# Two-layer conditioned trunk: gated FFNs with delta-rule and attention mixing

A Trainium2 kernel in Tile, and a series of changes to it. Each change is traced through the code, then its result is given.

The kernel keeps the residual stream in eight SBUF tiles `h` and streams weight units through the four `wr` slots. `w_split` turns each unit into high and low `F32R` parts, and TensorE accumulates three products of these parts into PSUM banks. Every few matmuls `tick` advances generator lanes for the delta rule, attention and post-processing, and also the sums that turn the conditioning vector into modulation columns in `mod`. Most intermediates share the 75 slots of tag `big`, which are taken in code order and freed after the last access. Tracked dependencies on tiles and slots order the engines and DMA queues.

## The inputs

The reference program's inputs, by name, type and shape:

~~~text
x: float32 [1, 512, 1024]
c: float32 [1, 1024]
ada_w: float32 [2, 1024, 9216]
ada_b: float32 [2, 9216]
ln_ffn1: float32 [2, 1024]
ln_mix: float32 [2, 1024]
ln_ffn2: float32 [2, 1024]
ffn1_wg: float32 [2, 1024, 2816]
ffn1_wu: float32 [2, 1024, 2816]
ffn1_wd: float32 [2, 2816, 1024]
w_in: float32 [2, 1024, 8464]
conv_w: float32 [2, 4, 3072]
a_log: float32 [2, 8]
dt_bias: float32 [2, 8]
dn_norm: float32 [2, 128]
w_a: float32 [2, 1024, 1024]
w_b: float32 [2, 768, 1024]
w_o: float32 [2, 1024, 1024]
ffn2_wg: float32 [2, 1024, 2816]
ffn2_wu: float32 [2, 1024, 2816]
ffn2_wd: float32 [2, 2816, 1024]
final_norm: float32 [1024]
~~~

## The kernel

This version passes the check below. Parts that the changes do not touch are left out, as marked.

~~~python
import math
from contextlib import ExitStack
import concourse.bass as bass
import concourse.tile as tile
from concourse import mybir
from concourse._compat import with_exitstack
F32 = mybir.dt.float32
F32R = mybir.dt.float32r
I32 = mybir.dt.int32
AF = mybir.ActivationFunctionType
OP = mybir.AluOpType
AX = mybir.AxisListType
PSUM = bass.MemoryType.PSUM
DRAM = bass.MemoryType.DRAM
L = 2
D = 1024
S = 512
NF = 8
FF = 22
NT = 4
DH = 8
EPS = 1e-6
SUMS, SPREAD = 24, 50
NBIG = 75
CHUNKS = ((0, 8), (8, 16), (16, 22))
T_BA = 32
T_DA = 33
T_GA = 51
T_GB = 59
MIX = ([("head", i) for i in range(4)] + [("pair", 0), ("pair", 1), ("head", 4), ("pair", 2), ("head", 5),
                                          ("pair", 3), ("head", 6), ("pair", 4), ("head", 7), ("pair", 5)])
def ffn_order():
    seq = []
    gu = list(range(FF))
    nxt = 0
    for ci, (lo, hi) in enumerate(CHUNKS):
        ahead = min(hi + 1, FF)
        while nxt < ahead:
            seq.append(("gu", gu[nxt]))
            nxt += 1
        seq.append(("down", ci))
    return seq
@with_exitstack
def trunk(ctx: ExitStack, tc: tile.TileContext, x, c, ada_w, ada_b, ln, w_gu, w_dn, w_in, conv_w,
# ... lines 45 to 47 left out
    const = ctx.enter_context(tc.tile_pool(name="const", bufs=1))
    wp = ctx.enter_context(tc.tile_pool(name="wp", bufs=1))
    bigp = ctx.enter_context(tc.tile_pool(name="bigp", bufs=NBIG))
    dnp = ctx.enter_context(tc.tile_pool(name="dnp", bufs=1))
    sp = ctx.enter_context(tc.tile_pool(name="sp", bufs=2))
    psp = ctx.enter_context(tc.tile_pool(name="psp", bufs=8, space=PSUM))
    drp = ctx.enter_context(tc.tile_pool(name="drp", bufs=2, space=DRAM))
    uid = [0]
    def nm(s):
        uid[0] += 1
        return f"{s}_{uid[0]}"
    def big(s, shape=(128, 512), dt=F32):
        return bigp.tile(list(shape), dt, name=nm(s), tag="big")
    def bank(s, shape=(128, 512)):
        return psp.tile(list(shape), F32, name=nm(s), tag="ps")
    def small(s, shape, dt=F32, bufs=2):
        return sp.tile(list(shape), dt, name=nm(s), tag=s, bufs=bufs)
    V, A, P, T = nc.vector, nc.scalar, nc.gpsimd, nc.tensor
    cm = const.tile([128, 4, 128], F32, name="cm")
    triu, after, ident, onesm = (cm[:, i, :] for i in range(4))
    caT = [big("ca") for i in range(2)]
    h = [big("h") for k in range(NF)]
    lnt = const.tile([128, 3 * L, NF], F32, name="lnt")
    fin = const.tile([128, NF], F32, name="fin")
    adab = const.tile([128, L, 72], F32, name="adab")
    mod = const.tile([128, L, 72], F32, name="mod")
    acc2 = const.tile([128, L, 72, 2], F32, name="acc2")
    cw = const.tile([128, L, 24, 4], F32, name="cw")
    dnn = const.tile([128, L], F32, name="dnn")
    alog = const.tile([128, L, DH], F32, name="alog")
    dtb = const.tile([128, L, DH], F32, name="dtb")
    for i in range(2):
        nc.sync.dma_start(out=caT[i], in_=bass.AP(tensor=c.tensor, offset=c.offset + 512 * i,
                                                  ap=[[0, 128], [1, 512]]))
    for k in range(NF):
        nc.sync.dma_start(out=h[k], in_=x[k])
    for t_, s_ in ((cm, cmask), (adab, ada_b), (lnt, ln), (fin, final_norm), (cw, conv_w), (dnn, dn_norm)):
        nc.scalar.dma_start(out=t_, in_=s_)
    for t_, s_ in ((alog, a_log), (dtb, dt_bias)):
        nc.scalar.dma_start(out=t_, in_=bass.AP(tensor=s_.tensor, offset=s_.offset,
                                                ap=[[0, 128], [DH, L], [1, DH]]))
    lanes = {"post": [], "dn0": [], "dn1": [], "at": []}
    def step(lane):
        q = lanes[lane]
        i = 0
        while i < len(q):
            if q[i][1] > 1:
                q[i][1] -= 1
            else:
                try:
                    q[i][1] = next(q[i][0]) or 1
                except StopIteration:
                    q.pop(i)
                    continue
            if lane != "post":
                return
            i += 1
    def run(lane, gen):
        lanes[lane].append([gen, 1])
    def tick():
        for n in lanes:
            step(n)
        ada_tick()
    def drain(*names):
        while any(lanes[n] for n in names):
            for n in lanes:
                step(n)
# ... lines 115 to 143 left out
    NRAW = 4
    st = {"load": 0, "split": 0, "use": 0, "ahead": 3}
    raws, splits = {}, {}
    def w_load():
        n = st["load"]
        if n >= len(units):
            return
        key, src, nk = units[n]
        r = wp.tile([128, nk, 128], F32, name=nm("wr"), tag="wr", bufs=NRAW)
        nc.sync.dma_start(out=r, in_=src.rearrange("p (k c) -> p k c", c=128))
        raws[n] = r
        st["load"] += 1
    def w_split():
        n = st["split"]
        while st["load"] <= n:
            w_load()
        nk = units[n][2]
        r = raws.pop(n)
        parts = []
        for k0 in range(0, nk, 4):
            m = min(4, nk - k0)
            wh, wl = big("wh", (128, m, 128), F32R), big("wl", (128, m, 128), F32R)
            A.activation(out=wh, in_=r[:, k0:k0 + m], func=AF.Copy)
            V.tensor_tensor(out=wl, in0=r[:, k0:k0 + m], in1=wh.bitcast(F32), op=OP.subtract)
            parts.append((wh, wl))
        splits[n] = [(parts[k // 4][0][:, k % 4, :], parts[k // 4][1][:, k % 4, :]) for k in range(nk)]
        st["split"] += 1
        w_load()
    def w_get(key, ahead=None):
        n = st["use"]
        ahead = st["ahead"] if ahead is None else ahead
        assert units[n][0] == key, (units[n][0], key)
        while st["split"] <= min(n + ahead, len(units) - 1):
            w_split()
        st["use"] += 1
        return splits.pop(n)
    Q = 4
    def mm_list(lst):
        for i, (ps, lhsT, rhs, start, stop) in enumerate(lst):
            T.matmul(ps, lhsT=lhsT, rhs=rhs, start=start, stop=stop)
            if i % Q == Q - 1:
                tick()
    def passes(w, xs, ks, sl=slice(0, S)):
        return ([(w[k][0], xs[k][0][:, sl]) for k in ks] + [(w[k][1], xs[k][0][:, sl]) for k in ks]
                + [(w[k][0], xs[k][1][:, sl]) for k in ks])
    def dense(key, xs):
        w = w_get(key)
        ps = bank("mm")
        lst = passes(w, xs, range(len(xs)))
        mm_list([(ps, a, b, i == 0, i == len(lst) - 1) for i, (a, b) in enumerate(lst)])
        return ps
    def dense_late(keys, xs):
        ws = [w_get(k_) for k_ in keys]
        pss = [bank("mm") for _ in keys]
        n = len(xs) - 1
        for w, ps in zip(ws, pss):
            lst = passes(w, xs, range(n))
            mm_list([(ps, a, b, i == 0, False) for i, (a, b) in enumerate(lst)])
        for w, ps in zip(ws, pss):
            lst = passes(w, xs, [n])
            mm_list([(ps, a, b, False, i == 2) for i, (a, b) in enumerate(lst)])
        return pss
    ada_seq = []
    for l in range(L):
# ... lines 208 to 213 left out
                cols += [8 * (g + 1) + k, 8 * g + k]
            cols += list(range(8 * (g + 2), 8 * (g + 3)))
        ada_seq += [(l, c_, i) for c_ in cols for i in range(2)]
    ada = {"pos": 0, "load": 0, "cnt": 0, "rate": 0.0, "stop": len(ada_seq)}
    ada_raw = {}
    NADA = 4
    def ada_load():
        n = ada["load"]
        if n < len(ada_seq):
            l, col, i = ada_seq[n]
            r = big("ad")
            nc.sync.dma_start(out=r, in_=ada_w[l, col][:, 512 * i:512 * i + 512])
            ada_raw[n] = r
            ada["load"] += 1
    def ada_step(split=False):
        n = ada["pos"]
        while ada["load"] < min(n + (NADA if ada["rate"] > 0 else 1), ada["stop"]):
            ada_load()
        l, col, i = ada_seq[n]
        r = ada_raw.pop(n)
        acc = acc2[:, l, col, i:i + 1]
        if split:
            P.tensor_tensor(out=r, in0=r, in1=caT[i], op=OP.mult)
            A.activation(out=r, in_=r, func=AF.Copy, scale=0.5, accum_out=acc)
        else:
            V.scalar_tensor_tensor(out=r, in0=r, scalar=0.5, in1=caT[i], op0=OP.mult, op1=OP.mult,
                                   accum_out=acc)
        ada["pos"] += 1
    def ada_tick():
        if ada["rate"] <= 0 or ada["pos"] >= ada["stop"]:
            return
        ada["cnt"] += ada["rate"]
        while ada["cnt"] >= 1 and ada["pos"] < ada["stop"]:
            ada["cnt"] -= 1
            ada_step()
    def ada_need(l, g):
        sl = slice(8 * g, 8 * g + 8)
        last = max(i for i, (l_, c_, _) in enumerate(ada_seq) if l_ == l and sl.start <= c_ < sl.stop)
        while ada["pos"] <= last:
            ada_step()
        m = mod[:, l, sl]
        V.tensor_tensor(out=m, in0=acc2[:, l, sl, 0], in1=acc2[:, l, sl, 1], op=OP.add)
        V.tensor_tensor(out=m, in0=m, in1=adab[:, l, sl], op=OP.add)
        return m
    def rsqrt_ops(E, v, n, s, iters=3):
        y = small(s + "y", [128, n])
        yi = small(s + "i", [128, n], I32)
        vh = small(s + "h", [128, n])
        a = small(s + "a", [128, n])
        E.tensor_scalar(out=yi, in0=v.bitcast(I32), scalar1=-0.5, scalar2=float(0x5F3759DF),
                        op0=OP.mult, op1=OP.add)
        yield y
        E.tensor_scalar(out=vh, in0=v, scalar1=-0.5, scalar2=None, op0=OP.mult)
        yield y
        cur = yi.bitcast(F32)
        for _ in range(iters):
            E.tensor_tensor(out=a, in0=cur, in1=cur, op=OP.mult)
            yield y
            E.tensor_tensor(out=a, in0=a, in1=vh, op=OP.mult)
            yield y
            if E is P:
                E.tensor_scalar(out=a, in0=a, scalar1=1.5, scalar2=None, op0=OP.add)
                yield y
                E.tensor_tensor(out=y, in0=a, in1=cur, op=OP.mult)
            else:
                E.scalar_tensor_tensor(out=y, in0=a, scalar=1.5, in1=cur, op0=OP.add, op1=OP.mult)
            yield y
            cur = y
    def rsqrt_small(E, v, n, s):
        for y in rsqrt_ops(E, v, n, s):
            pass
        return y
    nacc = {}
    HALF = [slice(0, 256), slice(256, 512)]
    def norm_sq(k, sl=slice(0, S)):
        if k == 0:
            nacc["t"] = big("acc")
        sq = nacc["t"] if k == 0 else big("sq")
        A.activation(out=sq[:, sl], in_=h[k][:, sl], func=AF.Square)
        def add():
            if k:
                V.tensor_tensor(out=nacc["t"][:, sl], in0=nacc["t"][:, sl], in1=sq[:, sl], op=OP.add)
        return add
    def norm_acc(k):
        norm_sq(k)()
    class Norm:
        def __init__(self, t0, n):
            self.t0, self.n, self.acc = t0, n, nacc["t"]
        def sums(self):
            self.ps = bank("ns")
            self.b = self.ps[:, :128 * self.n] if self.n < NT else bank("nb")
            c0 = 128 * self.n if self.n < NT else 0
            for i in range(self.n):
                t = self.t0 + i
                T.matmul(self.ps[:, c0 + i:c0 + i + 1], lhsT=self.acc[:, 128 * t:128 * t + 128],
                         rhs=onesm[:, 0:1], start=True, stop=True)
            self.src = self.ps[:, c0:c0 + self.n]
        def newton(self):
            v = small("nv", [128, self.n])
            V.tensor_scalar(out=v, in0=self.src, scalar1=1.0 / D, scalar2=EPS, op0=OP.mult, op1=OP.add)
            yield
            it = rsqrt_ops(V, v, self.n, "nr")
            for y in it:
                self.r = y
                yield
        def spread(self):
            for i in range(self.n):
                T.matmul(self.b[:, 128 * i:128 * i + 128], lhsT=self.r[:, i:i + 1].to_broadcast([128, 128]),
                         rhs=ident, start=True, stop=True)
    def gains(l, i):
        sh, sc = ada_need(l, 3 * i), ada_need(l, 3 * i + 1)
        G = small("G", [128, NF], bufs=4)
        V.scalar_tensor_tensor(out=G, in0=sc, scalar=1.0, in1=lnt[:, 3 * l + i, :], op0=OP.add, op1=OP.mult)
        return G, sh
    def u_ops(k, u, sl, b, G, sh):
        n = sl.stop - sl.start
        y1, y = big("y1"), big("y")
        V.tensor_tensor(out=y1[:, :n], in0=h[k][:, sl], in1=b, op=OP.mult)
        A.activation(out=u[0][:, sl], in_=y1[:, :n], func=AF.Identity, scale=G, bias=sh)
        P.tensor_scalar(out=y[:, :n], in0=y1[:, :n], scalar1=G, scalar2=sh, op0=OP.mult, op1=OP.add)
        def low():
            V.tensor_tensor(out=u[1][:, sl], in0=y[:, :n], in1=u[0][:, sl].bitcast(F32), op=OP.subtract)
        return low
    def pull(gen, n=1):
        for _ in range(n):
            next(gen, None)
    def tail(keys, xs, gt, nxt):
# ... lines 341 to 345 left out
        def mms(j, hf):
            lst = passes(ws[j], xs, range(nk), HALF[hf])
            return [(pss[j][:, HALF[hf]], a, b, i == 0, i == len(lst) - 1) for i, (a, b) in enumerate(lst)]
        def upd(j, hf):
            o, sl = o0 + j, HALF[hf]
            V.scalar_tensor_tensor(out=h[o][:, sl], in0=pss[j][:, sl], scalar=gt[:, o:o + 1], in1=h[o][:, sl],
                                   op0=OP.mult, op1=OP.add)
            return norm_sq(o, sl)
# ... lines 354 to 389 left out
        def first(k, hf):
            for w, p in zip(nws, pn):
                for part in range(2):
                    T.matmul(p[:, HALF[hf]], lhsT=w[k][part], rhs=us[k][0][:, HALF[hf]],
                             start=k == 0 and part == 0, stop=False)
        def late(hf):
            return [(p[:, HALF[hf]], w[k][0], us[k][1][:, HALF[hf]], False, k == NF - 1)
                    for w, p in zip(nws, pn) for k in range(NF)]
        def uo(k, hf):
            return u_ops(k, us[k], HALF[hf], (n0, n1)[hf].b, G[:, k:k + 1], sh[:, k:k + 1])
# ... lines 400 to 418 left out
        low()
        pull(g1, 20)
        lt = late(0)
        mm_list(lt[:8])
        n1.spread()
        low = None
        for k in range(NF):
            nlow = uo(k, 1)
            if low:
                low()
            low = nlow
            mm_list(lt[8 + 3 * k:11 + 3 * k])
        low()
        while st["split"] < st["use"] + 3:
            w_split()
        for k in range(NF):
            first(k, 1)
        mm_list(late(1))
        return us, pn
    def start(l, keys):
        join = {0: 2, 1: 2, 2: 1, 3: 1}
        for k in range(2):
            for _ in range(4):
                ada_load()
        w_load()
        w_load()
        one = small("one", [128, NF], bufs=1)
        for k in range(NF):
            norm_acc(k)
        V.tensor_scalar(out=one, in0=adab[:, l, 8:16], scalar1=1.0, scalar2=None, op0=OP.add)
        ws, us = [], []
        pss = [bank("mm") for _ in keys]
        def pieces(k):
            for i in range(4):
                ada_step(split=i % 2 == 1)
        pieces(0)
        nm_ = Norm(0, NT)
        nm_.sums()
        pull(nm_.newton(), 20)
        nm_.spread()
        low = None
        for k in range(NF):
            if k + 2 < NF:
                for _ in range(4):
                    ada_load()
            if k + 1 < NF:
                pieces(k + 1)
            for _ in range(join.get(k, 0)):
                ws.append(w_get(keys[len(ws)], ahead=0))
            sh, G = mod[:, l, k:k + 1], small("G", [128, 1], bufs=4)
            V.tensor_scalar(out=G, in0=acc2[:, l, 8 + k, 0:1], scalar1=acc2[:, l, 8 + k, 1:2],
                            scalar2=one[:, k:k + 1], op0=OP.add, op1=OP.add)
            V.tensor_scalar(out=sh, in0=acc2[:, l, k, 0:1], scalar1=acc2[:, l, k, 1:2],
                            scalar2=adab[:, l, k:k + 1], op0=OP.add, op1=OP.add)
            V.tensor_tensor(out=G, in0=G, in1=lnt[:, 3 * l, k:k + 1], op=OP.mult)
            us.append((big("uh", dt=F32R), big("ul", dt=F32R)))
            nlow = u_ops(k, us[k], slice(0, S), nm_.b, G, sh)
            if low:
                low()
            low = nlow
            old = len(ws) - join.get(k, 0)
            for j, w in enumerate(ws):
                for q in range(k if j < old else 0, k + 1):
                    for part in range(2):
                        T.matmul(pss[j], lhsT=w[q][part], rhs=us[q][0], start=q == 0 and part == 0, stop=False)
        low()
        w_load()
        w_load()
        while st["split"] < st["use"] + 3:
            w_split()
        for w, ps in zip(ws, pss):
            mm_list([(ps, w[k][0], us[k][1], False, k == NF - 1) for k in range(NF)])
        return us, pss
    def split(y, s):
        hi, lo = big(s + "h", dt=F32R), big(s + "l", dt=F32R)
        A.activation(out=hi, in_=y, func=AF.Copy)
        V.tensor_tensor(out=lo, in0=y, in1=hi.bitcast(F32), op=OP.subtract)
        return hi, lo
    def ffn(l, f, us, pss, nxt):
        act = {}
        st["ahead"] = 3
        ada["rate"] = 0.34
        ada["stop"] = 144 if (l, f) == (0, 0) else len(ada_seq)
        seq = ffn_order()
        gt = None
        for kind, i in seq:
            if kind == "gu":
                pg = pss.pop(0) if pss else dense(("gu", l, f, i, 0), us)
                t = big("t")
                A.activation(out=t, in_=pg, func=AF.Tanh, scale=0.5)
                g2 = big("g2")
                V.scalar_tensor_tensor(out=g2, in0=t, scalar=1.0, in1=pg, op0=OP.add, op1=OP.mult)
                pu = pss.pop(0) if pss else dense(("gu", l, f, i, 1), us)
                y = big("ay")
                V.tensor_tensor(out=y, in0=g2, in1=pu, op=OP.mult)
                act[i] = split(y, "a")
            else:
                if gt is None:
                    g_ = ada_need(l, 6 * f + 2)
                    gt = small("gt", [128, NF])
                    V.tensor_scalar(out=gt, in0=g_, scalar1=0.25, scalar2=None, op0=OP.mult)
                lo, hi = CHUNKS[i]
                xs = [act.pop(j) for j in range(lo, hi)]
                last = i == len(CHUNKS) - 1
                st["ahead"] = 4 if last else 3
                o = 0
                while o < (NF - 3 if last else NF):
                    if last and o:
                        st["ahead"] = 3 + o
                    if last and o == 0:
                        pd = dense_late([("dn", l, f, i, q) for q in range(3)], xs)
                    else:
                        pd = [dense(("dn", l, f, i, o), xs)]
                    for p in pd:
                        V.scalar_tensor_tensor(out=h[o], in0=p, scalar=gt[:, o:o + 1], in1=h[o],
                                               op0=OP.mult, op1=OP.add)
                        if last:
                            norm_acc(o)
                        o += 1
        ada["rate"] = 0.0
        return tail([("dn", l, f, i, q) for q in range(NF - 3, NF)], xs, gt, nxt)
    def mixer(l, us, pss, nxt):
        hd = {}
        sc = {}
        def g_chain(pba):
            ba = big("ba")
            A.activation(out=ba, in_=pba, func=AF.Copy)
            yield 2
            pt = bank("bat", [128, NT, 16])
            for t in range(NT):
                T.transpose(pt[:, t, :], ba[:16, 128 * t:128 * t + 128], ident[:16, :16])
            yield
            eb = small("eb", [128, NT, DH])
            A.activation(out=eb, in_=pt[:, :, :DH], func=AF.Exp, scale=-1.0)
            xa = small("xa", [128, NT, DH])
            V.tensor_tensor(out=xa, in0=pt[:, :, DH:], in1=dtb[:, l:l + 1, :].to_broadcast([128, NT, DH]),
                            op=OP.add)
            na = small("na", [128, NT, DH])
            V.scalar_tensor_tensor(out=na, in0=xa, scalar=-1.0, in1=xa, op0=OP.mult, op1=OP.min)
            ea = small("ea", [128, DH])
            A.activation(out=ea, in_=alog[:, l, :], func=AF.Exp)
            en = small("en", [128, NT, DH])
            A.activation(out=en, in_=na, func=AF.Exp)
            V.tensor_scalar(out=eb, in0=eb, scalar1=1.0, scalar2=None, op0=OP.add)
            beta = small("beta", [128, NT, DH])
            V.reciprocal(out=beta, in_=eb)
            yield 2
            dn_ = small("dn_", [128, NT, DH])
            V.tensor_scalar(out=dn_, in0=en, scalar1=2.0, scalar2=None, op0=OP.add)
            V.reciprocal(out=dn_, in_=dn_)
            V.tensor_tensor(out=en, in0=en, in1=dn_, op=OP.mult)
            V.tensor_tensor(out=dn_, in0=en, in1=en, op=OP.mult)
            p = small("pl", [128, NT, DH])
            V.tensor_scalar(out=p, in0=dn_, scalar1=2.0 / 15, scalar2=None, op0=OP.mult)
            for n in (13, 11, 9, 7, 5, 3):
                V.scalar_tensor_tensor(out=p, in0=p, scalar=2.0 / n, in1=dn_, op0=OP.add, op1=OP.mult)
            V.scalar_tensor_tensor(out=p, in0=p, scalar=2.0, in1=en, op0=OP.add, op1=OP.mult)
            V.scalar_tensor_tensor(out=p, in0=xa, scalar=0.0, in1=p, op0=OP.max, op1=OP.add)
            g = small("g", [128, NT, DH])
            V.scalar_tensor_tensor(out=g, in0=p, scalar=-1.0, in1=ea[:, None, :].to_broadcast([128, NT, DH]),
                                   op0=OP.mult, op1=OP.mult)
            yield 4
            pg = bank("gs", [128, 3, NT, DH])
            for i, m in enumerate((triu, after, onesm)):
                T.matmul(pg[:, i], lhsT=m, rhs=g, start=True, stop=True)
            yield
            ex = small("ex", [128, 3, NT, DH])
            A.activation(out=ex, in_=pg, func=AF.Exp)
            neg = small("neg", [128, NT, DH])
            V.tensor_scalar(out=neg, in0=ex[:, 0], scalar1=-1.0, scalar2=None, op0=OP.mult)
            sc.update(beta=beta, g=g, eg=ex[:, 0], ed=ex[:, 1], el=ex[:, 2], neg=neg)
        def qkv(kind, hh, ps):
            base = {"q": 0, "k": 8, "v": 16}[kind]
            w = cw[:, l, base + hh, :]
            y = big("cy")
            A.activation(out=y, in_=ps, func=AF.Copy, scale=w[:, 3:4])
            yield
            for j in range(1, 4):
# ... lines 597 to 599 left out
            t = big("ct")
            A.activation(out=t, in_=y, func=AF.Tanh, scale=0.5)
            yield 2
            s = big("cs" + kind)
# ... lines 604 to 610 left out
        def head_prep(hh, MT, i, ds_m):
            while ("v", hh) not in hd or "neg" not in sc or (hh >= 4 and "inv" not in hd):
                yield
            kT, qT, vT, sqq = hd["k", hh], hd["q", hh], hd["v", hh], hd.pop(("sqq", hh))
            pk = bank("pk", [128, NT, 128])
            for t in range(NT):
                T.transpose(pk[:, t, :], kT[:, 128 * t:128 * t + 128], ident)
            gu = big("gu", (128, NT, 128))
            P.tensor_tensor(out=gu, in0=triu[:, None, :].to_broadcast([128, NT, 128]),
                            in1=sc["g"][:, :, hh:hh + 1].to_broadcast([128, NT, 128]), op=OP.mult)
            yield 2
            sqk = big("sqk", (128, NT, 128))
            A.activation(out=sqk, in_=pk, func=AF.Square)
            kt = big("kt", (128, NT, 128))
            A.activation(out=kt, in_=pk, func=AF.Copy)
            ss = small("ss", [128, 2 * NT])
            V.tensor_reduce(out=ss[:, :NT], in_=sqk, axis=AX.X, op=OP.add)
            pq = bank("pq")
            for t in range(NT):
                T.matmul(pq[:, t:t + 1], lhsT=sqq[:, 128 * t:128 * t + 128], rhs=onesm[:, 0:1],
                         start=True, stop=True)
            yield 2
            V.tensor_copy(out=ss[:, NT:], in_=pq[:, :NT])
            pd = bank("pd", [128, NT, 128])
            T.matmul(pd, lhsT=after, rhs=gu, start=True, stop=True)
            P.tensor_scalar(out=ss, in0=ss, scalar1=4 * EPS, scalar2=None, op0=OP.add)
            r = rsqrt_small(P, ss, 2 * NT, "hr")
            cc = small("cc", [128, NT])
            P.tensor_tensor(out=cc, in0=r[:, :NT], in1=r[:, :NT], op=OP.mult)
            P.tensor_tensor(out=cc, in0=cc, in1=sc["beta"][:, :, hh], op=OP.mult)
            ced = small("ced", [128, NT])
            P.tensor_tensor(out=ced, in0=cc, in1=sc["ed"][:, :, hh], op=OP.mult)
# ... lines 643 to 649 left out
            E = big("E", (128, NT, 128))
# ... lines 651 to 681 left out
        def inverse(MT, X, W, ds_m, second):
            while second and "scan" not in hd:
                yield
            bt = dnp.tile([64, 32, 32], F32, name=nm("bt"), tag="bt")
            R = dnp.tile([64, 32, 32], F32, name=nm("R"), tag="R")
            nc.sync.dma_start(out=bt.rearrange("p j i -> p (j i)"),
                                in_=ds_m.rearrange("b g j i -> (b g) (j i)"))
            P.memset(R, 0.0)
            P.memset(R.rearrange("p j i -> p (j i)")[:, 0:1024:33], 1.0)
            P.memset(W, 0.0)
            P.memset(X, 0.0)
            yield 8
            for j in range(31):
                n, m = 31 - j, j + 1
                tmp = dnp.tile([64, 256], F32, name=nm("tmp"), tag="tmp")
                tv = tmp[:, :n * m].rearrange("p (a b) -> p a b", b=m)
                V.tensor_tensor(out=tv, in0=bt[:, j, j + 1:].unsqueeze(2).to_broadcast([64, n, m]),
                                in1=R[:, j:j + 1, :m].to_broadcast([64, n, m]), op=OP.mult)
                V.tensor_tensor(out=R[:, j + 1:, :m], in0=R[:, j + 1:, :m], in1=tv, op=OP.subtract)
                yield
            RT = dnp.tile([64, 32, 32], F32, name=nm("RT"), tag="bt")
            V.tensor_copy(out=RT, in_=R.rearrange("p j i -> p i j"))
            yield 4
            dss = []
            for src in (R, RT):
                ds_ = drp.tile([4, 16, 32, 32], F32, name=nm("ds"), tag="ds2")
                nc.sync.dma_start(out=ds_.rearrange("b g j i -> (b g) (j i)"),
                                  in_=src.rearrange("p j i -> p (j i)"))
                dss.append(ds_)
            yield 3
            for ds_, dst, wide in zip(dss, (X, W), (False, True)):
                for b in range(4):
                    c0 = 32 * b if wide else 32 * (b % 2)
                    nc.sync.dma_start(out=dst[32 * b:32 * b + 32, :, c0:c0 + 32],
                                        in_=ds_[b].rearrange("g j i -> j g i"))
            yield 8
# ... lines 718 to 723 left out
            Y = big("Y", (128, 16, 32))
# ... lines 725 to 744 left out
            for q in range(2):
# ... lines 746 to 752 left out
                Y = big("Y2", (128, 8, 64))
# ... lines 754 to 768 left out
        def scan(heads, W):
            st_ = None
            n = len(heads)
            for t in range(NT):
                tt = slice(128 * t, 128 * t + 128)
                if t:
# ... lines 775 to 778 left out
                    R = big("R", (128, 4, 128))
                    for i, hh in enumerate(heads):
                        V.scalar_tensor_tensor(out=R[:, i, :], in0=p1[:, i, :], scalar=sc["neg"][:, t, hh:hh + 1],
                                               in1=hd["vt", hh][:, t, :], op0=OP.mult, op1=OP.add)
                    po = bank("po", [128, 4, 128])
                    for i, hh in enumerate(heads):
                        T.matmul(po[:, i, :], lhsT=hd["q", hh][:, tt], rhs=st_[:, i, :], start=True, stop=True)
                    yield 2
                pw = bank("pw", [128, 4, 128])
                for i, hh in enumerate(heads):
                    T.matmul(pw[:, i, :], lhsT=W[:, 4 * i + t, :],
                             rhs=R[:, i, :] if t else hd["vt", hh][:, t, :], start=True, stop=True)
                if t:
                    o = big("o", (128, 4, 128))
                    for i, hh in enumerate(heads):
                        A.activation(out=o[:, i, :], in_=po[:, i, :], func=AF.Copy,
                                     scale=sc["eg"][:, t, hh:hh + 1])
                yield 2
                w = big("w", (128, 4, 128))
                A.activation(out=w, in_=pw, func=AF.Copy)
                yield 2
                if t < NT - 1:
                    pst = bank("pst", [128, 4, 128])
                    for i, hh in enumerate(heads):
                        T.matmul(pst[:, i, :], lhsT=hd["kt", hh][:, t, :], rhs=w[:, i, :], start=True, stop=True)
                    yield
                    new = big("st", (128, 4, 128))
                    if t == 0:
                        A.activation(out=new, in_=pst, func=AF.Copy)
                    else:
                        for i, hh in enumerate(heads):
                            V.scalar_tensor_tensor(out=new[:, i, :], in0=st_[:, i, :],
                                                   scalar=sc["el"][:, t, hh:hh + 1], in1=pst[:, i, :],
                                                   op0=OP.mult, op1=OP.add)
                    st_ = new
                po2 = bank("po2", [128, 4, 128])
                for i, hh in enumerate(heads):
                    T.matmul(po2[:, i, :], lhsT=hd["qk", hh][:, t, :], rhs=w[:, i, :], start=True, stop=True)
                yield 2
                if t:
                    V.tensor_tensor(out=o, in0=o, in1=po2, op=OP.add)
                else:
                    o = big("o", (128, 4, 128))
                    A.activation(out=o, in_=po2, func=AF.Copy)
                hd["o", heads[0], t] = o
                sq = big("osq", (128, 4, 128))
                A.activation(out=sq, in_=o, func=AF.Square)
                if t == 0:
                    hd["ss", heads[0]] = small("oss", [128, 4, NT])
                V.tensor_reduce(out=hd["ss", heads[0]][:, :, t], in_=sq, axis=AX.X, op=OP.add)
                if t == NT - 1:
                    hd["scan"] = True
            yield
            h0 = heads[0]
            rq = small("rqs", [128, 4, NT])
            for i, hh in enumerate(heads):
                P.tensor_copy(out=rq[:, i, :], in_=hd["rq", hh])
            ss = hd["ss", h0]
            P.tensor_tensor(out=ss, in0=ss, in1=rq, op=OP.mult)
            P.tensor_tensor(out=ss, in0=ss, in1=rq, op=OP.mult)
            P.tensor_scalar(out=ss, in0=ss, scalar1=1.0 / 128, scalar2=EPS, op0=OP.mult, op1=OP.add)
            r = rsqrt_small(P, ss.rearrange("p a b -> p (a b)"), 16, "or")
            ro = small("ro", [128, 4, NT])
            P.tensor_tensor(out=ro, in0=r.rearrange("p (a b) -> p a b", b=NT), in1=rq, op=OP.mult)
            yield 5
            for t in range(NT):
                o = hd["o", h0, t]
                V.tensor_tensor(out=o, in0=o, in1=ro[:, :, t:t + 1].to_broadcast([128, 4, 128]), op=OP.mult)
                if h0 == 0:
                    yield 3
                    od = drp.tile([128, 4, 128], F32, name=nm("od"), tag="od", bufs=4)
                    nc.sync.dma_start(out=od, in_=o)
                    hd["o", h0, t] = od
                yield
        def post(heads):
            if heads[0] == 0:
                for t in range(NT):
                    o = big("o", (128, 4, 128))
                    nc.sync.dma_start(out=o, in_=hd["o", 0, t])
                    hd["o", 0, t] = o
                yield 10
            for i, hh in enumerate(heads):
                pt = bank("pt", [128, NT, 128])
                for t in range(NT):
# ... lines 863 to 869 left out
        def attn():
            items = [(p, qt, a) for p in range(6) for qt in range(NT) for a in range(2)]
            N = len(items)
            pr, it = {}, {}
            for i in range(N + 5):
                if 4 <= i < N + 4:
                    x = it[i - 4]
                    x["PT"] = big("PT", (128, NT, 128))
                    n_ = items[i - 4][1] + 1
                    A.activation(out=x["PT"][:, :n_, :], in_=x["pT"][:, :n_, :], func=AF.Copy)
                if 1 <= i < N + 1:
                    p, qt, a = items[i - 1]
                    x, n = it[i - 1], (qt + 1) * 128
                    ps, sn, mx = x["s"], big("sn"), small("mx", [128, 1])
                    V.tensor_tensor_reduce(out=sn[:, :n], in0=ps[:, :n], in1=pr[p]["al"][a][:, 512 - n:],
                                           op0=OP.add, op1=OP.min, scale=-0.125, scalar=3.0e38, accum_out=mx)
                    ls, rl = small("ls", [128, 1]), small("rl", [128, 1])
                    A.activation(out=sn[:, :n], in_=sn[:, :n], func=AF.Exp, scale=-1.0, bias=mx, accum_out=ls)
                    V.reciprocal(out=rl, in_=ls)
                    V.tensor_scalar(out=sn[:, :n], in0=sn[:, :n], scalar1=rl, scalar2=None, op0=OP.mult)
                    x["sn"] = sn
                yield
                if 3 <= i < N + 3:
                    p, qt, a = items[i - 3]
                    x = it[i - 3]
                    x["pT"] = bank("aT", [128, NT, 128])
                    for kt in range(qt + 1):
                        T.transpose(x["pT"][:, kt, :], x["sn"][:, kt * 128:kt * 128 + 128], ident)
                yield
                if 5 <= i < N + 5:
                    p, qt, a = items[i - 5]
                    x, r = it.pop(i - 5), pr[p]
                    if (qt, a) == (0, 0):
                        r["ob"] = bank("ob")
                    for kt in range(qt + 1):
                        T.matmul(r["ob"][64 * a:64 * a + 64, qt * 128:qt * 128 + 128],
                                 lhsT=r["v"][:, kt, 64 * a:64 * a + 64], rhs=x["PT"][:, kt, :],
                                 start=kt == 0, stop=kt == qt)
                    if (qt, a) == (NT - 1, 1):
                        o_ = big("ob")
                        A.activation(out=o_, in_=r["ob"], func=AF.Copy)
                        hd["ob", p] = o_
                if i < N:
                    p, qt, a = items[i]
                    if (qt, a) == (0, 0):
                        while ("av", p) not in hd:
                            yield
                        r = pr[p] = {"al": []}
                        r["al"] = hd["al", p]
                        pv = bank("pav", [128, NT, 128])
                        for t in range(NT):
                            T.transpose(pv[:, t, :], hd["av", p][:, 128 * t:128 * t + 128], ident)
                        r["v"] = big("avt", (128, NT, 128))
                        A.activation(out=r["v"], in_=pv, func=AF.Copy)
                    n = (qt + 1) * 128
                    ps = bank("as")
                    T.matmul(ps[:, :n], lhsT=hd["aq", p][64 * a:64 * a + 64, qt * 128:n],
                             rhs=hd["ak", p][64 * a:64 * a + 64, :n], start=True, stop=True)
                    it[i] = {"s": ps}
                yield
# ... lines 930 to 933 left out
        hs = drp.tile([NF, 128, S], F32, name=nm("hs"), tag="hs")
# ... lines 935 to 937 left out
        for kind, i in MIX:
            if kind == "head":
                if i % 4 == 0:
                    grp = dict(MT=dnp.tile([128, 16, 128], F32, name=nm("MT"), tag="MT"),
                               X=dnp.tile([128, 16, 64], F32, name=nm("X"), tag="X"),
                               W=dnp.tile([128, 16, 128], F32, name=nm("W"), tag="W"),
                               ds=drp.tile([4, 16, 32, 32], F32, name=nm("dsm"), tag="dsm"))
# ... lines 945 to 949 left out
                if i % 4 == 3:
                    run(lane, inverse(grp["MT"], grp["X"], grp["W"], grp["ds"], i > 4))
                    run(lane, scan(list(range(i - 3, i + 1)), grp["W"]))
            else:
                hd["al", i] = []
                for a_ in range(2):
                    b_ = big("al")
                    nc.sync.dma_start(out=b_, in_=alibi[2 * i + a_])
                    hd["al", i].append(b_)
                for b, kd in enumerate(("aq", "ak", "av")):
                    ps = dense(("in", l, T_DA + 6 * b + i), us)
                    s = big(kd)
                    A.activation(out=s, in_=ps, func=AF.Copy)
                    hd[kd, i] = s
                if i == 0:
                    run("at", attn())
        sg = []
        for o in range(8):
            ps = dense(("in", l, T_GB + o), us)
            t = big("sg")
            A.activation(out=t, in_=ps, func=AF.Tanh, scale=0.5)
            sg.append(t)
        drain("at")
        obs = [split(hd["ob", p], "ob") for p in range(6)]
        for o in range(8):
            ps = dense(("b", l, o), obs)
            V.scalar_tensor_tensor(out=sg[o], in0=sg[o], scalar=1.0, in1=ps, op0=OP.add, op1=OP.mult)
        for o in range(8):
            ps = dense(("in", l, 24 + o), us)
            t = big("zt")
            A.activation(out=t, in_=ps, func=AF.Tanh, scale=0.5)
            V.scalar_tensor_tensor(out=t, in0=t, scalar=1.0, in1=ps, op0=OP.add, op1=OP.mult)
            hd["z", o] = t
# ... lines 983 to 985 left out
        for o in range(8):
            ps = dense(("in", l, T_GA + o), us)
            t = big("ga")
            A.activation(out=t, in_=ps, func=AF.Tanh, scale=0.5)
            ga.append(t)
        drain("dn0", "dn1")
# ... lines 992 to 1026 left out
def kernel(x, c, ada_w, ada_b, ln_ffn1, ln_mix, ln_ffn2, ffn1_wg, ffn1_wu, ffn1_wd, w_in, conv_w,
# ... lines 1028 to 1035 left out
    def cols(w):
        l_, k_, m_ = w.shape
        return np.ascontiguousarray(
            w.reshape(l_, k_ // 128, 128, m_ // 128, 128).transpose(0, 3, 2, 1, 4)).reshape(
                l_, m_ // 128, 128, k_)
    def per_part(v):
        v = np.asarray(v)
        v = v.reshape(v.shape[:-1] + (v.shape[-1] // 128, 128))
        return np.ascontiguousarray(np.moveaxis(v, -1, 0))
# ... lines 1045 to 1079 left out
    for name, a in arrays.items():
        a = np.ascontiguousarray(a)
        feed[f"in_{name}_dram"] = a
        args.append(nc.dram_tensor(f"in_{name}_dram", a.shape, mybir.dt.from_np(a.dtype), kind="ExternalInput").ap())
    args.append(nc.dram_tensor("out_0_dram", (NF, 128, S), F32, kind="ExternalOutput").ap())
# ... lines 1085 to 1093 left out
~~~

## The check

Each version is built for the chip and then run in the instruction-level simulator with its race detector on. The run must end, and the outputs must be finite and agree with the reference within bounds. A version can fail by a data race (a PSUM bank conflict among them), a semaphore race, a deadlock, NaN or inf, wrong values, a read of memory that it has not written, or a refusal by the build. The simulator fills memory that was never written with NaN and refuses most reads of bytes that still belong to an earlier tile. Tile gives a tile its slot at its first write; tiles of one tag take their slots in the order in which the code first writes them, while other ready work may be reordered; a deadlock over slots is found when the kernel is built.

## Change 1, to the kernel above

~~~diff
--- before.py
+++ after.py
@@ -695,9 +695,9 @@
                 n, m = 31 - j, j + 1
                 tmp = dnp.tile([64, 256], F32, name=nm("tmp"), tag="tmp")
                 tv = tmp[:, :n * m].rearrange("p (a b) -> p a b", b=m)
-                V.tensor_tensor(out=tv, in0=bt[:, j, j + 1:].unsqueeze(2).to_broadcast([64, n, m]),
+                P.tensor_tensor(out=tv, in0=bt[:, j, j + 1:].unsqueeze(2).to_broadcast([64, n, m]),
                                 in1=R[:, j:j + 1, :m].to_broadcast([64, n, m]), op=OP.mult)
-                V.tensor_tensor(out=R[:, j + 1:, :m], in0=R[:, j + 1:, :m], in1=tv, op=OP.subtract)
+                P.tensor_tensor(out=R[:, j + 1:, :m], in0=R[:, j + 1:, :m], in1=tv, op=OP.subtract)
                 yield
             RT = dnp.tile([64, 32, 32], F32, name=nm("RT"), tag="bt")
             V.tensor_copy(out=RT, in_=R.rearrange("p j i -> p i j"))
~~~

The two tensor_tensor instructions in each of the 31 steps of inverse, the product into tmp and the subtraction from R, move from the vector engine to gpsimd. Two things are to be checked: whether each step's accesses to R and the single tmp slot stay ordered on gpsimd, and whether RT takes the slot of bt only after the last gpsimd read of bt.

In step `j` the first instruction reads `bt[:, j, j + 1:]` and `R[:, j:j + 1, :m]` and writes `tv`; the second reads `tv` and rewrites `R[:, j + 1:, :m]` element by element. Row p of every operand lies on the same partition. The Trainium skill's GPSIMD Engine Reference says consecutive Pool instructions do not hold the cores together, but core k serves partitions 16k to 16k+15 of each, so of `R` and `tmp` a core reads only rows it wrote. `n + m` is 32, so `tv` needs at most 16 × 16 = 256 elements, the width of `tmp`. The next `tmp` takes the one slot after the subtraction that read the previous one. The steps stay ordered.

`RT` has `tag="bt"` in a pool with `bufs=1`, and its first write is the `V.tensor_copy` coded after all 31 steps. The last read of `bt` is `bt[:, 30, 31:]`, so the slot passes on only after that gpsimd read. The same copy reads `R`, so it also waits for step 30's subtraction. No tile, tag or order of first writes changes.

Verdict: it passes the check.

Result: the version passed the check.

## Change 2, to the kernel above

~~~diff
--- before.py
+++ after.py
@@ -253,7 +253,7 @@
             ada_step()
         m = mod[:, l, sl]
         V.tensor_tensor(out=m, in0=acc2[:, l, sl, 0], in1=acc2[:, l, sl, 1], op=OP.add)
-        V.tensor_tensor(out=m, in0=m, in1=adab[:, l, sl], op=OP.add)
+        V.scalar_tensor_tensor(out=m, in0=m, scalar=0.5, in1=adab[:, l, sl], op0=OP.mult, op1=OP.add)
         return m
     def rsqrt_ops(E, v, n, s, iters=3):
         y = small(s + "y", [128, n])
~~~

In ada_need, the addition of adab to m becomes a scalar_tensor_tensor that first multiplies m by 0.5. Two things are to be checked: whether the sums in acc2 reach ada_need with the factor 0.5 still to be applied, and whether the columns of mod that start computes directly from acc2 carry the same scaling as those from ada_need.

`ada_step` has two paths into `acc2`. The vector path accumulates with `scalar=0.5` and `op0=OP.mult`. The split path multiplies by `caT[i]` on gpsimd and then accumulates with `func=AF.Copy, scale=0.5`. Both columns `acc2[:, l, col, 0]` and `acc2[:, l, col, 1]` therefore already carry the factor 0.5. `ada_need` adds the two and now multiplies their sum by 0.5 again before it adds `adab`. The conditioning term is left with a factor of 0.25 of the raw products, which is half of what it should be.

`start` reads `acc2` without `ada_need`: `sh` is the two sums plus `adab`, and `G` is the two sums plus `one`, times `lnt`. These columns, 0 to 15 of the starting layer, keep the single factor. Columns from `ada_need` feed `sh` and `sc` in `gains` and `gt` in `ffn`, so later shifts, gains and residual gates all use a different scale.

Each wrong `gt` scales the updates of `h`, and the error passes through every following block. Nothing is out of order, and the outputs are finite but wrong.

Verdict: it gives wrong values.

Result: the version gave wrong values.

~~~text
output 0 (1, 512, 1024): relative error 6.239e-01 (under 2e-2 is asked for); farthest at (0, 479, 655): 14.336044311523438 for -1.3648706674575806
~~~

## Change 3, to the kernel above

~~~diff
--- before.py
+++ after.py
@@ -6,6 +6,7 @@
 from concourse._compat import with_exitstack
 F32 = mybir.dt.float32
 F32R = mybir.dt.float32r
+BF = mybir.dt.bfloat16
 I32 = mybir.dt.int32
 AF = mybir.ActivationFunctionType
 OP = mybir.AluOpType
@@ -82,9 +83,9 @@
     for k in range(NF):
         nc.sync.dma_start(out=h[k], in_=x[k])
     for t_, s_ in ((cm, cmask), (adab, ada_b), (lnt, ln), (fin, final_norm), (cw, conv_w), (dnn, dn_norm)):
-        nc.scalar.dma_start(out=t_, in_=s_)
+        nc.gpsimd.dma_start(out=t_, in_=s_)
     for t_, s_ in ((alog, a_log), (dtb, dt_bias)):
-        nc.scalar.dma_start(out=t_, in_=bass.AP(tensor=s_.tensor, offset=s_.offset,
+        nc.gpsimd.dma_start(out=t_, in_=bass.AP(tensor=s_.tensor, offset=s_.offset,
                                                 ap=[[0, 128], [DH, L], [1, DH]]))
     lanes = {"post": [], "dn0": [], "dn1": [], "at": []}
     def step(lane):
@@ -217,27 +218,23 @@
     ada = {"pos": 0, "load": 0, "cnt": 0, "rate": 0.0, "stop": len(ada_seq)}
     ada_raw = {}
     NADA = 4
-    def ada_load():
+    def ada_load(q):
         n = ada["load"]
         if n < len(ada_seq):
             l, col, i = ada_seq[n]
             r = big("ad")
-            nc.sync.dma_start(out=r, in_=ada_w[l, col][:, 512 * i:512 * i + 512])
+            q.dma_start(out=r, in_=ada_w[l, col][:, 512 * i:512 * i + 512])
             ada_raw[n] = r
             ada["load"] += 1
-    def ada_step(split=False):
+    def ada_step():
         n = ada["pos"]
         while ada["load"] < min(n + (NADA if ada["rate"] > 0 else 1), ada["stop"]):
-            ada_load()
+            ada_load(nc.sync)
         l, col, i = ada_seq[n]
         r = ada_raw.pop(n)
-        acc = acc2[:, l, col, i:i + 1]
-        if split:
-            P.tensor_tensor(out=r, in0=r, in1=caT[i], op=OP.mult)
-            A.activation(out=r, in_=r, func=AF.Copy, scale=0.5, accum_out=acc)
-        else:
-            V.scalar_tensor_tensor(out=r, in0=r, scalar=0.5, in1=caT[i], op0=OP.mult, op1=OP.mult,
-                                   accum_out=acc)
+        j = small("junk", [128, 512], BF, bufs=1)
+        V.scalar_tensor_tensor(out=j, in0=r, scalar=1.0, in1=caT[i], op0=OP.mult, op1=OP.mult,
+                               accum_out=acc2[:, l, col, i:i + 1])
         ada["pos"] += 1
     def ada_tick():
         if ada["rate"] <= 0 or ada["pos"] >= ada["stop"]:
@@ -246,14 +243,14 @@
         while ada["cnt"] >= 1 and ada["pos"] < ada["stop"]:
             ada["cnt"] -= 1
             ada_step()
-    def ada_need(l, g):
-        sl = slice(8 * g, 8 * g + 8)
+    def ada_need(l, g, k=None):
+        sl = slice(8 * g, 8 * g + 8) if k is None else slice(8 * g + k, 8 * g + k + 1)
         last = max(i for i, (l_, c_, _) in enumerate(ada_seq) if l_ == l and sl.start <= c_ < sl.stop)
         while ada["pos"] <= last:
             ada_step()
         m = mod[:, l, sl]
         V.tensor_tensor(out=m, in0=acc2[:, l, sl, 0], in1=acc2[:, l, sl, 1], op=OP.add)
-        V.tensor_tensor(out=m, in0=m, in1=adab[:, l, sl], op=OP.add)
+        V.scalar_tensor_tensor(out=m, in0=m, scalar=0.5, in1=adab[:, l, sl], op0=OP.mult, op1=OP.add)
         return m
     def rsqrt_ops(E, v, n, s, iters=3):
         y = small(s + "y", [128, n])
@@ -437,55 +434,30 @@
         return us, pn
     def start(l, keys):
         join = {0: 2, 1: 2, 2: 1, 3: 1}
-        for k in range(2):
-            for _ in range(4):
-                ada_load()
-        w_load()
-        w_load()
-        one = small("one", [128, NF], bufs=1)
         for k in range(NF):
             norm_acc(k)
-        V.tensor_scalar(out=one, in0=adab[:, l, 8:16], scalar1=1.0, scalar2=None, op0=OP.add)
         ws, us = [], []
         pss = [bank("mm") for _ in keys]
-        def pieces(k):
-            for i in range(4):
-                ada_step(split=i % 2 == 1)
-        pieces(0)
-        nm_ = Norm(0, NT)
-        nm_.sums()
-        pull(nm_.newton(), 20)
-        nm_.spread()
-        low = None
         for k in range(NF):
-            if k + 2 < NF:
-                for _ in range(4):
-                    ada_load()
-            if k + 1 < NF:
-                pieces(k + 1)
+            for _ in range(4):
+                ada_load(nc.sync)
             for _ in range(join.get(k, 0)):
                 ws.append(w_get(keys[len(ws)], ahead=0))
-            sh, G = mod[:, l, k:k + 1], small("G", [128, 1], bufs=4)
-            V.tensor_scalar(out=G, in0=acc2[:, l, 8 + k, 0:1], scalar1=acc2[:, l, 8 + k, 1:2],
-                            scalar2=one[:, k:k + 1], op0=OP.add, op1=OP.add)
-            V.tensor_scalar(out=sh, in0=acc2[:, l, k, 0:1], scalar1=acc2[:, l, k, 1:2],
-                            scalar2=adab[:, l, k:k + 1], op0=OP.add, op1=OP.add)
-            V.tensor_tensor(out=G, in0=G, in1=lnt[:, 3 * l, k:k + 1], op=OP.mult)
+            if k == 0:
+                nm_ = Norm(0, NT)
+                nm_.sums()
+                pull(nm_.newton(), 20)
+                nm_.spread()
+            sh, sc = ada_need(l, 0, k), ada_need(l, 1, k)
+            G = small("G", [128, 1], bufs=4)
+            V.scalar_tensor_tensor(out=G, in0=sc, scalar=1.0, in1=lnt[:, 3 * l, k:k + 1], op0=OP.add, op1=OP.mult)
             us.append((big("uh", dt=F32R), big("ul", dt=F32R)))
-            nlow = u_ops(k, us[k], slice(0, S), nm_.b, G, sh)
-            if low:
-                low()
-            low = nlow
+            u_ops(k, us[k], slice(0, S), nm_.b, G, sh)()
             old = len(ws) - join.get(k, 0)
             for j, w in enumerate(ws):
                 for q in range(k if j < old else 0, k + 1):
                     for part in range(2):
                         T.matmul(pss[j], lhsT=w[q][part], rhs=us[q][0], start=q == 0 and part == 0, stop=False)
-        low()
-        w_load()
-        w_load()
-        while st["split"] < st["use"] + 3:
-            w_split()
         for w, ps in zip(ws, pss):
             mm_list([(ps, w[k][0], us[k][1], False, k == NF - 1) for k in range(NF)])
         return us, pss
~~~

The change simplifies start to per-column ada_need calls, drops its prefetching, writes ada_step products to a bf16 junk tile, moves 0.5 into ada_need, and issues the constant loads from gpsimd. Two things are to be checked: whether every value taken from acc2 is halved exactly once, and whether ada_need with k advances ada_seq past both halves of its column before reading acc2.

`ada_step` now has one path, with `scalar=1.0`, so `acc2` receives the full products of `r` and `caT[i]`. The accumulator goes to the fp32 `acc2`; the bf16 `j` is never read. In `start` the two `V.tensor_scalar` reads of `acc2` are gone, and `sh` and `sc` come from `ada_need`, which applies `scalar=0.5` to the sum of both halves before adding `adab`. Every printed reader of `acc2` is that function, so each value is halved once. `G` is `(sc + 1)` times `lnt`, the same formula as with `one`.

With `k` given, `sl` is one column. `ada_seq` holds that column with `i` = 0 and 1, and `last` is the larger index, so `while ada["pos"] <= last` has coded both accumulations before the addition reads them. `ada_step` itself loads any entry that is not yet loaded.

Without prefetching, `w_split` runs `w_load` until its unit is present and then loads one more, so in code order at most two loaded units are unsplit in `start`, and none of its loads needs a slot that a later split must free. The constant loads remain plain copies with tracked readers.

Verdict: it passes the check.

Result: the version passed the check.

## Change 4, to the kernel above

This one passes the check and is taken as given; a later change starts from it.

~~~diff
--- before.py
+++ after.py
@@ -497,7 +497,7 @@
     def ffn(l, f, us, pss, nxt):
         act = {}
         st["ahead"] = 3
-        ada["rate"] = 0.34
+        ada["rate"] = 0.42
         ada["stop"] = 144 if (l, f) == (0, 0) else len(ada_seq)
         seq = ffn_order()
         gt = None
@@ -521,6 +521,8 @@
                 xs = [act.pop(j) for j in range(lo, hi)]
                 last = i == len(CHUNKS) - 1
                 st["ahead"] = 4 if last else 3
+                if last:
+                    ada["rate"] = 0.0
                 o = 0
                 while o < (NF - 3 if last else NF):
                     if last and o:
@@ -535,7 +537,6 @@
                         if last:
                             norm_acc(o)
                         o += 1
-        ada["rate"] = 0.0
         return tail([("dn", l, f, i, q) for q in range(NF - 3, NF)], xs, gt, nxt)
     def mixer(l, us, pss, nxt):
         hd = {}
@@ -543,7 +544,7 @@
         def g_chain(pba):
             ba = big("ba")
             A.activation(out=ba, in_=pba, func=AF.Copy)
-            yield 2
+            yield 4
             pt = bank("bat", [128, NT, 16])
             for t in range(NT):
                 T.transpose(pt[:, t, :], ba[:16, 128 * t:128 * t + 128], ident[:16, :16])
@@ -577,7 +578,7 @@
             g = small("g", [128, NT, DH])
             V.scalar_tensor_tensor(out=g, in0=p, scalar=-1.0, in1=ea[:, None, :].to_broadcast([128, NT, DH]),
                                    op0=OP.mult, op1=OP.mult)
-            yield 4
+            yield 10
             pg = bank("gs", [128, 3, NT, DH])
             for i, m in enumerate((triu, after, onesm)):
                 T.matmul(pg[:, i], lhsT=m, rhs=g, start=True, stop=True)
@@ -837,7 +838,9 @@
             P.tensor_tensor(out=ss, in0=ss, in1=rq, op=OP.mult)
             P.tensor_tensor(out=ss, in0=ss, in1=rq, op=OP.mult)
             P.tensor_scalar(out=ss, in0=ss, scalar1=1.0 / 128, scalar2=EPS, op0=OP.mult, op1=OP.add)
-            r = rsqrt_small(P, ss.rearrange("p a b -> p (a b)"), 16, "or")
+            for n_, r in enumerate(rsqrt_ops(P, ss.rearrange("p a b -> p (a b)"), 16, "or")):
+                if n_ % 3 == 2:
+                    yield
             ro = small("ro", [128, 4, NT])
             P.tensor_tensor(out=ro, in0=r.rearrange("p (a b) -> p a b", b=NT), in1=rq, op=OP.mult)
             yield 5
@@ -906,8 +909,11 @@
                                  lhsT=r["v"][:, kt, 64 * a:64 * a + 64], rhs=x["PT"][:, kt, :],
                                  start=kt == 0, stop=kt == qt)
                     if (qt, a) == (NT - 1, 1):
-                        o_ = big("ob")
-                        A.activation(out=o_, in_=r["ob"], func=AF.Copy)
+                        if p < 5:
+                            o_ = big("ob")
+                            A.activation(out=o_, in_=r["ob"], func=AF.Copy)
+                        else:
+                            o_ = split(r["ob"], "ob")
                         hd["ob", p] = o_
                 if i < N:
                     p, qt, a = items[i]
@@ -965,12 +971,14 @@
                     run("at", attn())
         sg = []
         for o in range(8):
+            if o == 7:
+                obs = [split(hd["ob", p], "ob") for p in range(4)]
             ps = dense(("in", l, T_GB + o), us)
             t = big("sg")
             A.activation(out=t, in_=ps, func=AF.Tanh, scale=0.5)
             sg.append(t)
         drain("at")
-        obs = [split(hd["ob", p], "ob") for p in range(6)]
+        obs += [split(hd["ob", 4], "ob"), hd["ob", 5]]
         for o in range(8):
             ps = dense(("b", l, o), obs)
             V.scalar_tensor_tensor(out=sg[o], in0=sg[o], scalar=1.0, in1=ps, op0=OP.add, op1=OP.mult)
~~~

## Change 5, to the kernel above

~~~diff
--- before.py
+++ after.py
@@ -465,6 +465,7 @@
                 pieces(k + 1)
             for _ in range(join.get(k, 0)):
                 ws.append(w_get(keys[len(ws)], ahead=0))
+                w_load()
             sh, G = mod[:, l, k:k + 1], small("G", [128, 1], bufs=4)
             V.tensor_scalar(out=G, in0=acc2[:, l, 8 + k, 0:1], scalar1=acc2[:, l, 8 + k, 1:2],
                             scalar2=one[:, k:k + 1], op0=OP.add, op1=OP.add)
@@ -482,8 +483,6 @@
                     for part in range(2):
                         T.matmul(pss[j], lhsT=w[q][part], rhs=us[q][0], start=q == 0 and part == 0, stop=False)
         low()
-        w_load()
-        w_load()
         while st["split"] < st["use"] + 3:
             w_split()
         for w, ps in zip(ws, pss):
~~~

In start, a w_load is added after each w_get of the join loop, and the two w_load calls after the loop are removed. Two things are to be checked: whether the units that the closing w_split loop pops from raws have been loaded, and whether a wr load waiting on nc.sync for one of the NRAW slots leaves the ada_load transfers behind it able to reach ada_step.

The `join` values sum to 2 + 2 + 1 + 1 = 6 calls of `w_get`. Each call makes one load inside `w_split` and now one more, so 2 + 12 = 14 loads are coded by the end of the loop, against six splits. The closing loop splits until `st["split"]` is 9, popping units 6, 7 and 8, and `w_split` also loads any missing unit itself. In the bookkeeping, `raws` has them all.

The slots are another matter. After the calls at `k` = 0, units 2 to 5 fill all four. At `k` = 1, splitting unit 2 lets unit 6 in, and splitting unit 3 lets unit 7 in. The `w_load` that ends unit 3's split asks for unit 8, with units 4 to 7 unsplit. Unit 4 is split only at `k` = 2, after four `ada_load` calls.

In the order that `tc.manual_schedule()` fixes, those four DMAs stand behind unit 8's load on `nc.sync`, which is waiting for the slot. Their `ad` tiles share tag `big` with unit 4's `wh` and must be written first. Unit 8 waits for that split, the split for the `ad` tiles, and they for unit 8. The build cannot proceed.

Verdict: it deadlocks.

Result: the version deadlocked.

~~~text
DeadlockException: Deadlock detected!
Tile wr_80_292 (needed by I-293, InstDMACopy from kernel.py::153) is waiting for a slot of tag 'wr' of pool 'wp' (bufs=4); all of that tag's slots are held by wr_59_239, wr_60_241, wr_74_280, wr_75_282.
If the tiles on a line above must be live at the same time, raise bufs= for their tag or give some of them another tag.
  line 1087, in kernel: with tile.TileContext(nc) as tc:
~~~

## Change 6, on top of change 4

~~~diff
--- before.py
+++ after.py
@@ -696,9 +696,9 @@
                 n, m = 31 - j, j + 1
                 tmp = dnp.tile([64, 256], F32, name=nm("tmp"), tag="tmp")
                 tv = tmp[:, :n * m].rearrange("p (a b) -> p a b", b=m)
-                V.tensor_tensor(out=tv, in0=bt[:, j, j + 1:].unsqueeze(2).to_broadcast([64, n, m]),
+                P.tensor_tensor(out=tv, in0=bt[:, j, j + 1:].unsqueeze(2).to_broadcast([64, n, m]),
                                 in1=R[:, j:j + 1, :m].to_broadcast([64, n, m]), op=OP.mult)
-                V.tensor_tensor(out=R[:, j + 1:, :m], in0=R[:, j + 1:, :m], in1=tv, op=OP.subtract)
+                P.tensor_tensor(out=R[:, j + 1:, :m], in0=R[:, j + 1:, :m], in1=tv, op=OP.subtract)
                 yield
             RT = dnp.tile([64, 32, 32], F32, name=nm("RT"), tag="bt")
             V.tensor_copy(out=RT, in_=R.rearrange("p j i -> p i j"))
~~~

In inverse, the multiplication into tmp and the subtraction from R in each elimination step are issued on gpsimd in place of the vector engine. Two things are to be checked: whether the operands bt, R and tmp all lie in memory that gpsimd can access, and whether the vector copy into RT waits for the final gpsimd accesses to R and bt.

`bt` and `R` are `[64, 32, 32]` tiles and `tmp` is `[64, 256]`, all from `dnp`, which is made by `tc.tile_pool(name="dnp", bufs=1)` with no `space` argument. That is SBUF, which gpsimd reads and writes; PSUM is closed to it. The broadcast inputs are zero-step free dimensions, as in the gpsimd product that writes `gu`. Rows of all three tiles align by partition, so cores 0 to 3 each work on their own 16 rows from step to step. Every operand is reachable.

The last step, `j` = 30, multiplies `bt[:, 30, 31:]` by `R[:, 30:31, :31]` and subtracts from `R[:, 31:, :31]`. `V.tensor_copy` then reads `R`, so it has a tracked dependency on that subtraction, which is now on another engine and gets a semaphore wait. Its output `RT` carries `tag="bt"` with one slot, and the slot is released only after every access to `bt`, including that multiplication.

Against the version it starts from, the yields, the tiles and the code order of first writes are unchanged, so slots are requested in the same sequence.

Verdict: it passes the check.

Result: the version passed the check.
